# A change to a kernel

A Trainium2 kernel in raw Bass. Each change is traced through the code before it is run; then its result is given, and at the end why.

## The inputs

From the reference program:

~~~python
D_MODEL = 1024
BATCH = 1
SEQ = 256
DEPTH = 2
GRID_W = 64
CTX_LEN = 256
FNET_GROUPS = 4
FNET_CH = 64
D_FNET = FNET_GROUPS * FNET_CH
MLA_HEADS = 6
MLA_Q_RANK = 256
MLA_KV_RANK = 128
MLA_NOPE = 64
MLA_ROPE = 32
MLA_QK = MLA_NOPE + MLA_ROPE
MLA_V = 64
SWA_HEADS = 6
SWA_KV_HEADS = 2
SWA_HEAD_DIM = 64
WINDOW = 128
BLOCK = 128
Q_BLOCK = 128
D_MIX = D_FNET + MLA_HEADS * MLA_V + SWA_HEADS * SWA_HEAD_DIM
IN_SIZES = (D_FNET, MLA_Q_RANK, MLA_KV_RANK, MLA_ROPE,
            SWA_HEADS * SWA_HEAD_DIM, SWA_KV_HEADS * SWA_HEAD_DIM, SWA_KV_HEADS * SWA_HEAD_DIM)
D_IN = sum(IN_SIZES)
IN_SPLITS = tuple(int(v) for v in np.cumsum(IN_SIZES)[:-1])
N_EXPERTS = 16
N_EXPERT_GROUPS = 4
EXPERTS_PER_GROUP = N_EXPERTS // N_EXPERT_GROUPS
TOP_K = 2
D_EXPERT = 512
ROPE_THETA = 10000.0
EPS = 1e-6
kernel_name = "hybrid_dit_fnet_mla_swa_moe"
~~~

The reference program's inputs, by name, type and shape:

~~~text
x: float32 [1, 256, 1024]
c: float32 [1, 1024]
ctx: float32 [1, 256, 1024]
c_ctx: float32 [1024]
ada_w: float32 [2, 1024, 6144]
ada_b: float32 [2, 6144]
norm1_g: float32 [2, 1024]
norm2_g: float32 [2, 1024]
w_in: float32 [2, 1024, 1312]
fnet_w: float32 [2, 4, 64, 64]
mla_cq_g: float32 [2, 256]
mla_ckv_g: float32 [2, 128]
mla_w_uq: float32 [2, 256, 576]
mla_w_uk: float32 [2, 128, 384]
mla_w_uv: float32 [2, 128, 384]
mla_q_g: float32 [2, 96]
mla_k_g: float32 [2, 96]
swa_q_g: float32 [2, 64]
swa_k_g: float32 [2, 64]
swa_sink: float32 [2, 6]
w_out: float32 [2, 1024, 1024]
router_w: float32 [1024, 16]
router_b: float32 [16]
exp_w_gate: float32 [2, 16, 1024, 512]
exp_w_up: float32 [2, 16, 1024, 512]
exp_w_down: float32 [2, 16, 512, 1024]
~~~

## The kernel

This version passes the check below. Parts that the changes do not touch are left out, as marked.

~~~python
from contextlib import ExitStack
import concourse.bass as bass
from concourse import mybir
F32 = mybir.dt.float32
F32R = mybir.dt.float32r
BF16 = mybir.dt.bfloat16
F16 = mybir.dt.float16
I32 = mybir.dt.int32
ALU = mybir.AluOpType
ACT = mybir.ActivationFunctionType
AX = mybir.AxisListType
P = 128
D = 1024
KT = D // P
# ... lines 15 to 19 left out
NH, QKD, HD, KVH = 6, 96, 64, 2
# ... lines 21 to 37 left out
CONST_W = 2001
N_SMALL = 14
B_ID, B_MASK, B_TRI, B_ONE = 0, 128, 640, 768
CONST_B = 896
G_CQ, G_CKV, G_MQ, G_MK, G_SQ, G_SK, G_W = 0, 256, 384, 480, 576, 640, 704
class Stage:
    def __init__(self, sem, items=()):
        self.sem = sem
# ... lines 46 to 71 left out
def build(nc, x, c, ctx, c_ctx, ada_w, ada_b, norm1_g, norm2_g, w_in, fnet_w, mla_cq_g, mla_ckv_g,
          mla_w_uq, mla_w_uk, mla_w_uv, mla_q_g, mla_k_g, swa_q_g, swa_k_g, swa_sink, w_out, router_w,
          router_b, exp_w_gate, exp_w_up, exp_w_down, consts, consts_b, out):
    es = ExitStack()
    def sem(name):
        return es.enter_context(nc.semaphore(name))
# ... lines 78 to 85 left out
    cst = sb("cst", [P, CONST_W])
    cstb = sb("cstb", [P, CONST_B], BF16)
# ... lines 88 to 93 left out
    rwf = sb("rwf", [P, KT, NE])
    rw = sb("rw", [P, KT, 2, NE], F32R)
    rb = sb("rb", [P, NE])
# ... lines 97 to 102 left out
    KIB = 1024
# ... lines 104 to 106 left out
    def at(name, off, shape, dt=F32):
        return nc.alloc_sbuf_tensor_at(name, shape, dt, offset=r_base + off)
    xs = at("xs", 0, [P, NTILES, D])
    gb = at("gb", 16 * KIB, [P, 2, D])
    xn = at("xn", 24 * KIB, [P, 2, D])
    hg = at("hg", 24 * KIB, [P, 2, D])
    s_act = at("s_act", 32 * KIB, [P, 512])
    a_act = at("a_act", 34 * KIB, [P, 512])
    at_hi = at("at_hi", 36 * KIB, [P, 4, P], F32R)
    at_lo = at("at_lo", 38 * KIB, [P, 4, P], F32R)
    yb = at("yb", 40 * KIB, [P, 2, D])
    otmp = at("otmp", 40 * KIB, [P, 2, CHUNK])
    junk = at("junk", 44 * KIB, [P, D])
    gain2 = at("gain2", 32 * KIB, [P, D])
    hgt_hi = at("hgt_hi", 48 * KIB, [P, 2, KT, P], F32R)
    hgt_lo = at("hgt_lo", 56 * KIB, [P, 2, KT, P], F32R)
    ab = at("ab", 48 * KIB, [P, 2, 2, D])
    yy = at("yy", 48 * KIB, [P, 2, 2, D])
    rt_off = 64 * KIB
# ... lines 126 to 137 left out
    pair = at("pair", 34 * KIB, [P, 16, 4, 4])
    pair2 = at("pair2", 35 * KIB, [P, 16, 4, 4])
# ... lines 140 to 147 left out
    gres = rt("gres", [P, 4, NE])
    posm = rt("posm", [P, 4, NE], F16, 2)
    posf = rt("posf", [P, 4, NE])
    iota16 = rt("iota16", [P, P], F16, 2)
    pay = rt("pay", [P, 4, NE, 8], BF16, 2)
    oh = at("oh", 32 * KIB, [P, 2, 4, P], BF16)
    info = rt("info", [P, NE, 8])
    tokf = rt("tokf", [P, NE])
    oobf = rt("oobf", [P, NE])
    gate_s = rt("gate_s", [P, NE])
    idxg = rt("idxg", [P, NE], I32)
    idxs = rt("idxs", [P, NE], I32)
    cur_g = rt("cur_g", [P, 2], I32)
    cur_s = rt("cur_s", [P, 2], I32)
    most = rt("most", [P, 1], I32)
    info_o = rt("info_o", [P, 8])
    calc_o = rt("calc_o", [P, 4])
    idx_o = rt("idx_o", [P, 2], I32)
    tick = rt("tick", [P, 1])
    c_raw = at("c_raw", 64 * KIB, [P, KT, 2])
    c_act = at("c_act", 64 * KIB + 64, [P, KT, 2])
    comb = at("comb", 64 * KIB + 128, [4, P])
    c_st = at("c_st", 65 * KIB, [P, KT, P], F32R)
    rowp = at("rowp", 32 * KIB, [4, 2, 512])
    row2 = at("row2", 36 * KIB, [2, ROWS, 512])
    cb_raw = at("cb_raw", 60 * KIB, [P, CONST_B])
    pr = at("pr", 0, [P, NTILES, D_IN])
    o = NTILES * D_IN * 4
    qk0 = at("qk0", o, [P, 2 * NH, QKD]); o += 2 * NH * QKD * 4
    sq = at("sq", o, [P, 2 * NH * QKD]); o += 2 * NH * QKD * 4
    cn0 = at("cn0", o, [P, 384])
    o += 384 * 4
    ct0 = at("ct0", o, [P, 3, P]); o += 384 * 4
    kdup = at("kdup", o, [P, 2, 2, HD]); o += 256 * 4
    qt_m = at("qt_m", o, [QKD, NH, 256]); o += NH * 256 * 4
    qt_s = at("qt_s", o, [P, 3, 256]); o += 3 * 256 * 4
    kt_m = at("kt_m", o, [QKD, NH, 512]); o += NH * 512 * 4
    kt_s = at("kt_s", o, [P, KVH, 512]); o += KVH * 512 * 4
    qk = [qk0, at("qk1", o, [P, 2 * NH, QKD])]
    cn = [cn0, at("cn1", o + 4608, [P, 384])]
    ct = [ct0, at("ct1", o + 6144, [P, 3, P])]
    pb = at("pb", o, [P, 2, 512]); o += 1024 * 4
    ptb = at("ptb", o, [P, 2, 4, 256]); o += 2048 * 4
    fab = at("fab", o - 4096, [P, 2, 2, 256])
    turn_tmp = at("turn_tmp", o - 4096, [P, 512])
    mx = at("mx", o, [P, 2]); o += 32
    nb = at("nb", o, [P, 2]); o += 32
    sm = at("sm", o, [P, 2]); o += 32
    esk = at("esk", o, [P, 2]); o += 32
    assert o <= REGION, o
    ada_d = nc.dram_tensor("ada_rows", (2, DEPTH * 6 * D), F32).ap()
    h2_d = nc.dram_tensor("h2_rows", (NTILES * P, D), F32).ap()
    y_d = nc.dram_tensor("y_rows", (NTILES * P * 2, D), F32).ap()
    x_d = nc.dram_tensor("x_rows", (SEQ, D), F32).ap()
    identf = cst[:, C_ID:C_ID + P]
    identb = cstb[:, B_ID:B_ID + P]
    dft = cst[:, C_DFT:C_DFT + 1024].rearrange("p (k n) -> p k n", k=2)
    chan = cst[:, C_CHAN:C_CHAN + 256].rearrange("p (s n) -> p s n", s=2)
    rope = cst[:, C_ROPE:C_ROPE + 384].rearrange("p (t n) -> p t n", t=2)
# ... lines 207 to 212 stand in the diff
    setup_dve, setup_act = sem("setup_dve"), sem("setup_act")
    dve_chain, act_chain, pool_chain = sem("dve_chain"), sem("act_chain"), sem("pool_chain")
    ada_copied, ada_comb, ada_row = sem("ada_copied"), sem("ada_comb"), sem("ada_row")
    ada_bias_in = sem("ada_bias_in")
    ada_stored = [sem(f"ada_stored{i}") for i in range(ROWS)]
    ab_in, gb_in = sem("ab_in"), sem("gb_in")
    norms = [(l, w) for l in L for w in (1, 2)]
    def norm_bank(l, w):
        return 4 if (l, w) == (0, 1) else 0
    def norm_tiles(l, w):
        return [2, 3, 0, 1] if w == 1 else out_tiles(l)
    tile_items = [(l, w, t) for l, w in norms for t in norm_tiles(l, w)]
    ab_ready = Stage(sem("ab_ready"), norms)
    sumsq = Stage(sem("sumsq"), tile_items)
    mean_ready = Stage(sem("mean_ready"), tile_items)
    rstd_ready = Stage(sem("rstd_ready"), tile_items)
    h_scaled = Stage(sem("h_scaled"), tile_items)
    h_ready = Stage(sem("h_ready"), tile_items)
    ht_full = Stage(sem("ht_full"), tile_items)
    ht_hi = Stage(sem("ht_hi"), tile_items)
    ht_split = Stage(sem("ht_split"), tile_items)
# ... lines 234 to 264 left out
        Stage(sem(n), units) for n in ("s_full", "nb_ready", "exp_done", "p_norm", "pt_full", "pt_copied"))
# ... lines 266 to 285 left out
        sem(n) for n in ("lg_full", "aff_ready", "msk_ready", "pos_full", "info_full", "idx_ready"))
# ... lines 287 to 290 left out
        sem(n) for n in ("silu_done", "a_ready", "ta_full", "at_hi_done", "at_split"))
    y_ready, tg_full, hgt_hi_done, hgt_split, cur_g_ready, cur_s_ready = (
        sem(n) for n in ("y_ready", "tg_full", "hgt_hi_done", "hgt_split", "cur_g_ready", "cur_s_ready"))
# ... lines 294 to 297 left out
    x_stored = sem("x_stored")
    def layer_sems(name):
        return [sem(f"{name}_{l}") for l in L]
    v_turn, v_oh, v_info, v_idx, v_step, v_gathered, v_scattered = (layer_sems(n) for n in (
        "v_turn", "v_oh", "v_info", "v_idx", "v_step", "v_gathered", "v_scattered"))
    v_rows_full, v_rows_hi, v_rows_lo, v_silu, v_act, v_act_full, v_act_hi, v_act_lo, v_y = (layer_sems(n) for n in (
        "v_rows_full", "v_rows_hi", "v_rows_lo", "v_silu", "v_act", "v_act_full", "v_act_hi", "v_act_lo", "v_y"))
    v_landed = [[sem(f"v_landed{j}_{l}") for j in range(SPL)] for l in L]
    v_hi, v_lo, v_used, v_shift = (layer_sems(n) for n in ("v_hi", "v_lo", "v_used", "v_shift"))
    def more_rounds(l):
        return len(out_tiles(l)) * P // SLOTS - 1
    def overflow(eng, l, one_round, each=None):
        eng.wait_ge(idx_ready, 2 * l + 2)
        biggest = eng.value_load(most[0:1, 0:1], min_val=0, max_val=NTILES * P)
        with eng.If(biggest > SLOTS):
            with eng.Fori(0, more_rounds(l)) as c:
                if each is not None:
                    each(c)
                with eng.Fori(0, NE) as e:
                    n = c * NE + e
                    eng.wait_ge(v_turn[l], n + 1)
                    if each is not None:
# ... lines 320 to 326 stand in the diff
            n[0] += 1
            ins.then_inc(s, 1)
            eng.wait_ge(s, n[0])
        return link
    def load_unit(sp, u, src, i=None, width=512):
        if u >= RAW:
            sp.wait_ge(w_lo, plus(u - RAW + 1, 12, i))
        sp.dma_start(raw[u % RAW][:, :, 0:width], src).then_inc(w_landed[u % RAW], 16)
    def split_hi(act, u, i=None, width=512):
        act.wait_ge(w_landed[u % RAW], plus(16 * (u // RAW + 1), 48, i))
        if u >= SPL:
            act.wait_ge(w_used, plus(u - SPL + 1, 12, i))
        nc.scalar.activation(whi[u % SPL][:, :, 0:width], raw[u % RAW][:, :, 0:width], ACT.Copy).then_inc(w_hi, 1)
    def split_lo(dve, u, i=None, width=512):
        dve.wait_ge(w_hi, plus(u + 1, 12, i))
        nc.vector.tensor_tensor(wlo[u % SPL][:, :, 0:width], raw[u % RAW][:, :, 0:width],
                                whi[u % SPL][:, :, 0:width].bitcast(F32), ALU.subtract).then_inc(w_lo, 1)
    def await_unit(pe, u, i=None):
        pe.wait_ge(w_lo, plus(u + 1, 12, i))
    def product3(out_, hi, lo, whi_, wlo_, first, last):
        nc.tensor.matmul(out_, hi, whi_, start=first, stop=False)
        nc.tensor.matmul(out_, hi, wlo_, start=False, stop=False)
# ... lines 349 to 356 left out
    def out_src(l, ch, kh):
        return w_out[l].rearrange("(kh kk p) n -> kh p kk n", kh=2, p=P)[kh][:, :, ch * 512:(ch + 1) * 512]
    def e_src(w, l, e, part):
        we = w[l][bass.ds(e, 1)]
        if part < 2:
            return we.rearrange("e (kh kk p) n -> kh p (e kk) n", kh=2, p=P)[part]
        return we.rearrange("e (kk p) n -> p (e kk) n", p=P)[:, :, (part - 2) * 512:(part - 1) * 512]
    def after_turn(l, e):
        return u_exp(l) + 6 * e + 4
    def e_base(l, e_s):
        return u_exp(l) + (0 if e_s == 0 else 4 + 6 * (e_s - 1))
    def ada_first(eng, body):
        body(0, None)
        with eng.Fori(0, 2) as i:
            body(ADA_BODY, i)
    def ada_last(eng, body):
        body(3 * ADA_BODY, None)
    def ab_src(s, l, k):
        off = (l * 6 + k) * D
        return ada_d[s, off:off + D].partition_broadcast(P)
    def row_bc(v, l, n):
        return v[l, 0:n].partition_broadcast(P)
# ... lines 379 to 396 stand in the diff
            for ch in range(3):
                for kh in range(2):
                    load_unit(sp, u_in(l) + 2 * ch + kh, in_src(l, ch, kh), width=IN_WIDTH[ch])
            for ch in range(2):
                for kh in range(2):
                    load_unit(sp, u_out(l) + 2 * ch + kh, out_src(l, ch, kh))
            def turn(e, e_s, i, first=False):
                b = e_base(l, e_s)
                for kh in range(2):
                    load_unit(sp, b + kh, e_src(exp_w_gate, l, e, kh), i)
                n = 2
                if not first:
                    for ch in range(2):
                        load_unit(sp, b + 2 + ch, e_src(exp_w_down, l, e - 1, 2 + ch), i)
                    n = 4
                for kh in range(2):
                    load_unit(sp, b + n + kh, e_src(exp_w_up, l, e, kh), i)
            turn(0, 0, None, True)
            with sp.Fori(0, 7) as i:
                turn(i * 2 + 1, 1, i)
                turn(i * 2 + 2, 2, i)
            turn(15, 15, None)
            for ch in range(2):
                load_unit(sp, e_base(l, 16) + ch, e_src(exp_w_down, l, 15, 2 + ch))
            def one_round(e, n):
                for j in range(EXP_UNITS):
                    if j >= SPL:
                        sp.wait_ge(v_lo[l], n * EXP_UNITS + (j - SPL + 1))
                    w = (exp_w_gate, exp_w_up, exp_w_down)[j // 2]
                    sp.dma_start(raw[j % SPL][:], e_src(w, l, e, j % 2 + 2 * (j >= 4))).then_inc(v_landed[l][j % SPL], 16)
            overflow(sp, l, one_round)
    @block.tensor
    def _(pe):
        def ada(g0, i):
            for j in range(ADA_BODY):
                g = g0 + j
                if g >= 2:
                    pe.wait_ge(ada_copied, plus(g - 1, ADA_BODY, i))
                for kh in range(2):
                    u = 2 * g + kh
                    await_unit(pe, u, i)
                    for kk in range(4):
                        k = 4 * kh + kk
                        nc.tensor.matmul(ps[:, g % 2, :], c_st[:, k, :], whi[u % SPL][:, kk, :], start=k == 0, stop=False)
                        mm = nc.tensor.matmul(ps[:, g % 2, :], c_st[:, k, :], wlo[u % SPL][:, kk, :], start=False, stop=k == KT - 1)
                    mm.then_inc(w_used, 1)
# ... lines 443 to 448 stand in the diff
            nc.tensor.matmul(ps[:, 2 + g % 2, :], comb[:], rowp[0:4, g % 2, :],
                             start=True, stop=True).then_inc(ada_comb, 1)
        def norm(l, w):
            tiles = norm_tiles(l, w)
            if w == 2:
                pe.wait_ge(op_scaled.sem, op_scaled.after((l, 1, tiles[-1])))
            elif l:
                pe.wait_ge(y_ready, NE * l)
            for n, t in enumerate(tiles):
                pe.wait_ge(h_ready.sem, h_ready.after((l, w, t)))
                if n >= 2:
                    pe.wait_ge(ht_split.sem, ht_split.after((l, w, tiles[n - 2])))
                for k in range(KT):
                    mm = nc.tensor.transpose(ps[:, norm_bank(l, w) + 2 * (n % 2) + k // 4, k % 4 * P:(k % 4 + 1) * P],
                                             xn[:, n % 2, k * P:(k + 1) * P], identf)
                mm.then_inc(ht_full.sem, 1)
                if w == 2 and n:
                    logits(l, tiles[n - 1])
            if w == 2:
                logits(l, tiles[-1]).then_inc(lg_full, 1)
        def logits(l, t):
            pe.wait_ge(ht_split.sem, ht_split.after((l, 2, t)))
            for k in range(KT):
                for part in (t_hi, t_lo):
                    mm = nc.tensor.matmul(ps[:, 4, t * 2 * NE:(t + 1) * 2 * NE], part[:, k, t * P:(t + 1) * P],
                                          rw[:, k, :, :].rearrange("p a e -> p (a e)"), start=k == 0 and part is t_hi,
# ... lines 475 to 636 left out
        def route(l):
# ... lines 638 to 640 left out
            for t in range(nt + 1):
                last = min(t, nt - 1)
                for t2 in range(last + 1):
                    mm = nc.tensor.matmul(ps[:, 5, t * NE:(t + 1) * NE], cstb[:, (B_TRI if t2 == t else B_ONE):][:, 0:P],
# ... lines 645 to 684 left out
        def experts(l):
# ... lines 686 to 710 left out
            def one_round(e, n):
# ... lines 712 to 717 left out
                pe.wait_ge(v_gathered[l], n * 16 + 16)
                for k in range(KT):
                    mm = nc.tensor.transpose(ps[:, k // 4, k % 4 * P:(k % 4 + 1) * P], hg[:, 0, k * P:(k + 1) * P], identf)
                mm.then_inc(v_rows_full[l], 1)
                pe.wait_ge(v_rows_lo[l], n + 1)
                for j in range(4):
                    pe.wait_ge(v_lo[l], n * EXP_UNITS + (j + 1))
                    for kk in range(4):
                        k = 4 * (j % 2) + kk
                        mm = product3(ps[:, 2 + j // 2, :], hgt_hi[:, 0, k, :], hgt_lo[:, 0, k, :],
                                      whi[j % SPL][:, kk, :], wlo[j % SPL][:, kk, :], k == 0, k == KT - 1)
                    mm.then_inc(v_used[l], 1)
                pe.wait_ge(v_act[l], n + 1)
                for k in range(4):
                    mm = nc.tensor.transpose(ps[:, 4, k * P:(k + 1) * P], a_act[:, k * P:(k + 1) * P], identf)
                mm.then_inc(v_act_full[l], 1)
                pe.wait_ge(v_act_lo[l], n + 1)
                for j in range(4, EXP_UNITS):
                    pe.wait_ge(v_lo[l], n * EXP_UNITS + (j + 1))
                    for k in range(4):
                        mm = product3(ps[:, 1 + j, :], at_hi[:, k, :], at_lo[:, k, :],
# ... lines 739 to 748 stand in the diff
            if l:
                norm(l, 1)
            in_proj(l)
            channel_mix(l)
            for s in [1, 0]:
                for part in (prep_first, prep_last):
                    for t in (2 * s, 2 * s + 1):
                        part(l, t)
                if s in jobs(l):
                    fourier(l, s)
                    attend(l, s)
            out_proj(l)
            norm(l, 2)
            route(l)
            experts(l)
    @block.scalar
    def _(act):
        link = make_chain(act, act_chain)
        def ada(g0, i):
            for j in range(ADA_BODY):
                g = g0 + j
                for kh in range(2):
                    split_hi(act, 2 * g + kh, i)
                if g:
                    copy_rows(g - 1, i)
        def copy_rows(g, i):
            act.wait_ge(w_used, plus(2 * g + 2, 12, i))
# ... lines 776 to 786 stand in the diff
                act.wait_ge(x_in, 32)
            for n, t in enumerate(tiles):
                if w == 2:
                    act.wait_ge(x_upd.sem, x_upd.after((l, 1, t)))
                elif l:
                    act.wait_ge(x_fin.sem, x_fin.after((l - 1, t)))
                if n:
                    act.wait_ge(sumsq.sem, sumsq.after((l, w, tiles[n - 1])))
                nc.scalar.activation(junk[:], xs[:, t, :], ACT.Square, accum_out=ss[:, t:t + 1]).then_inc(sumsq.sem, 1)
            if w == 2:
                act.wait_ge(w_used, u_out(l) + OUT_UNITS)
            for t in tiles:
                act.wait_ge(ht_full.sem, ht_full.after((l, w, t)))
                b = norm_bank(l, w) + 2 * (tiles.index(t) % 2)
                nc.scalar.activation(t_hi[:, :, t * P:(t + 1) * P],
                                     ps[:, b:b + 2, :].rearrange("p b (k t) -> p (b k) t", t=P), ACT.Copy).then_inc(ht_hi.sem, 1)
        def in_proj(l):
            if l:
                act.wait_ge(x_stored, 32)
            for ch in range(3):
                for kh in range(2):
                    split_hi(act, u_in(l) + 2 * ch + kh, width=IN_WIDTH[ch])
# ... lines 809 to 815 left out
        def evacuate(l, ch):
            n = IN_WIDTH[ch]
            for t in in_tiles(l, ch):
                if t >= XT:
                    await_p(act, l, ch, t)
                    nc.scalar.activation(pr[:, t, ch * 512:ch * 512 + n], ps[:, (4 if ch % 2 == 0 else 0) + t, 0:n],
                                         ACT.Copy).then_inc(p_act.sem, 1)
# ... lines 823 to 825 left out
        def copy(out_, in_):
            return nc.scalar.activation(out_, in_, ACT.Copy)
        def square(out_, in_, **kw):
            return nc.scalar.activation(out_, in_, ACT.Square, **kw)
        def prep_squares(l, t):
# ... lines 831 to 834 left out
            else:
                act.wait_ge(setup_dve, 3)
# ... lines 837 to 843 left out
        def prep_heads(l, t):
# ... lines 845 to 852 left out
            if q:
                for n in range(2):
                    b = take((l, t, f"q{n}"))
                    src = ps[:, b, 0:288]
                    square(sq[:, n * 288:(n + 1) * 288], src)
                    copy(qk[par][:, 3 * n:3 * n + 3, :], src.rearrange("p (h d) -> p h d", d=QKD)).then_inc(ring_free.sem, 1)
# ... lines 859 to 863 left out
            src = ps[:, b, 0:384].rearrange("p (h d) -> p h d", d=HD)
            square(sqk[:, :, 0:HD], src).then_inc(qk_squares.sem, 1)
            copy(qk[par][:, NH:2 * NH, 0:HD], src).then_inc(ring_free.sem, 1)
# ... lines 867 to 872 left out
        def prep_turned(l, t):
# ... lines 874 to 876 left out
            for what, dst, at_ in (("tq", qt_m, cols), ("tk", kt_m, keys)):
                if what == "tq" and not q:
                    continue
                for n in range(2):
                    b = take((l, t, f"{what}{n}"))
                    h1 = min(4 * n + 4, NH)
                    copy(dst[:, 4 * n:h1, at_], ps[0:QKD, b, 0:(h1 - 4 * n) * P].rearrange("p (h t) -> p h t", t=P)).then_inc(ring_free.sem, 1)
# ... lines 884 to 888 left out
        def fourier(l, s):
            for ch in range(2):
                b = take((l, s, f"f{ch}"))
                nc.scalar.activation(fab[:, ch, :, :].rearrange("p a t -> p (a t)"), ps[:, b, :], ACT.Copy).then_inc(ring_free.sem, 1)
            b = take((l, s, "fy"))
            src = ps[:, b, :].rearrange("p (c t) -> p c t", c=2)
            nc.scalar.activation(t_hi[:, 0:2, s * 256:(s + 1) * 256], src, ACT.Copy).then_inc(fmix_hi.sem, 1)
            nc.scalar.activation(fab[:, 0, :, :], src, ACT.Copy).then_inc(ring_free.sem, 1)
        def attend(l, s):
# ... lines 898 to 915 left out
            def copy_probs(n):
# ... lines 917 to 921 left out
                nc.scalar.activation(ptb[:, h % 2, 0:nk, q * P:(q + 1) * P],
                                     ps[:, 6 + unit_pos[u] % 2, 0:nk * P].rearrange("p (k t) -> p k t", t=P),
                                     ACT.Copy).then_inc(pt_copied.sem, 1)
            def mixed(h):
# ... lines 926 to 928 left out
                nc.scalar.activation(t_hi[r:r + 64, row // P, s * 256:(s + 1) * 256], ps[r:r + 64, 2 + h % 2, 0:256], ACT.Copy).then_inc(mix_hi.sem, 1)
# ... lines 930 to 945 left out
        def experts(l):
            def rows_hi(e, par, i):
# ... lines 948 to 950 left out
                nc.scalar.activation(hgt_hi[:, par, :, :], ps[:, 0:2, :].rearrange("p b (k t) -> p (b k) t", t=P),
                                     ACT.Copy).then_inc(hgt_hi_done, 1)
            def act_hi(e, i):
                act.wait_ge(ta_full, plus(l * NE + e + 1, 2, i))
                act.wait_ge(w_used, plus(after_turn(l, e) - 2, 12, i))
                nc.scalar.activation(at_hi[:], ps[:, 4, :].rearrange("p (k t) -> p k t", t=P), ACT.Copy).then_inc(at_hi_done, 1)
# ... lines 957 to 961 left out
            def gated(e, par, b, i, ei):
# ... lines 963 to 965 left out
                for ch in range(2):
                    y = nc.scalar.activation(yb[:, par, ch * 512:(ch + 1) * 512], ps[:, 5 + ch, :], ACT.Copy,
# ... lines 968 to 995 left out
            gated(NE - 1, 1, b, None, NE - 1)
            def one_round(e, n):
                def hi(j):
                    act.wait_ge(v_landed[l][j % SPL], n * 32 + (16 + 16 * (j // SPL)))
                    if j >= SPL:
                        act.wait_ge(v_used[l], n * EXP_UNITS + (j - SPL + 1))
                    nc.scalar.activation(whi[j % SPL][:], raw[j % SPL][:], ACT.Copy).then_inc(v_hi[l], 1)
                for j in range(SPL):
                    hi(j)
                act.wait_ge(v_rows_full[l], n + 1)
                nc.scalar.activation(hgt_hi[:, 0, :, :], ps[:, 0:2, :].rearrange("p b (k t) -> p (b k) t", t=P),
                                     ACT.Copy).then_inc(v_rows_hi[l], 1)
                act.wait_ge(v_used[l], n * EXP_UNITS + 2)
                nc.scalar.activation(s_act[:], ps[:, 2, :], ACT.Silu).then_inc(v_silu[l], 1)
                for j in range(SPL, EXP_UNITS):
                    hi(j)
                act.wait_ge(v_act_full[l], n + 1)
                nc.scalar.activation(at_hi[:], ps[:, 4, :].rearrange("p (k t) -> p k t", t=P), ACT.Copy).then_inc(v_act_hi[l], 1)
                act.wait_ge(v_used[l], n * EXP_UNITS + EXP_UNITS)
                for ch in range(2):
                    y = nc.scalar.activation(yb[:, 0, ch * 512:(ch + 1) * 512], ps[:, 5 + ch, :], ACT.Copy, scale=calc_o[:, 2:3])
# ... lines 1017 to 1022 stand in the diff
        for l in L:
            if l:
                norm(l, 1)
            in_proj(l)
            act.wait_ge(ring_full.sem, ring_full.after((l, "m")))
            nc.scalar.activation(mch[:].rearrange("p a b n -> p (a b n)"), ps[:, ring_pos[(l, "m")] % 3, :], ACT.Copy).then_inc(ring_free.sem, 1)
            for s in [1, 0]:
                for part in (prep_squares, prep_root, prep_heads, prep_head_root, prep_turned):
                    for t in (2 * s, 2 * s + 1):
                        part(l, t)
                if s in jobs(l):
                    fourier(l, s)
                    attend(l, s)
            out_proj(l)
            norm(l, 2)
            route(l)
            experts(l)
    @block.vector
    def _(dve):
        link = make_chain(dve, dve_chain)
        v = nc.vector
# ... lines 1044 to 1052 stand in the diff
                g = g0 + j
                for kh in range(2):
                    split_lo(dve, 2 * g + kh, i)
                if g >= 2:
                    take_row(g - 2, i)
        def take_row(g, i):
            dve.wait_ge(ada_comb, plus(g + 1, ADA_BODY, i))
            if g >= ROWS:
                dve.wait_ge(ada_stored[g % ROWS], plus(16 * (g // ROWS), 16 * ADA_BODY // ROWS, i))
            v.tensor_copy(row2[:, g % ROWS, :], ps[0:2, 2 + g % 2, :]).then_inc(ada_row, 1)
        def norm(l, w):
            tiles = norm_tiles(l, w)
            dve.wait_ge(ab_in, 80 * (ab_ready.after((l, w))))
            for s in range(2):
                r = v.scalar_tensor_tensor(out=ab[:, s, 0, :], in0=ab[:, s, 0, :], scalar=1.0, in1=gb[:, 0, :] if w == 1 else gain2[:],
                                           op0=ALU.add, op1=ALU.mult)
            r.then_inc(ab_ready.sem, 1)
            dve.wait_ge(ab_ready.sem, ab_ready.after((l, w)))
            for t in tiles:
                dve.wait_ge(sumsq.sem, sumsq.after((l, w, t)))
                v.tensor_scalar(ms[:, t:t + 1], ss[:, t:t + 1], 1.0 / D, EPS, ALU.mult, ALU.add).then_inc(mean_ready.sem, 1)
            if w == 2:
# ... lines 1075 to 1085 left out
            def rest(n):
# ... lines 1087 to 1090 left out
                v.tensor_tensor(t_lo[:, :, sl], ps[:, b:b + 2, :].rearrange("p b (k t) -> p (b k) t", t=P),
                                t_hi[:, :, sl].bitcast(F32), ALU.subtract).then_inc(ht_split.sem, 1)
# ... lines 1093 to 1128 left out
        def mean(par, c0, c1):
            a = ss2[:, par, c0:c1]
            link(v.tensor_tensor(a, a, cst[:, C_INVN + c0:C_INVN + c1], ALU.mult))
            return v.tensor_tensor(a, a, cst[:, C_INVN + 22 + c0:C_INVN + 22 + c1], ALU.add)
# ... lines 1133 to 1195 left out
        def fourier(l, s):
# ... lines 1197 to 1199 left out
            v.tensor_tensor(t_lo[:, 0:2, sl], fab[:, 0, :, :], t_hi[:, 0:2, sl].bitcast(F32), ALU.subtract).then_inc(fmix_lo.sem, 1)
        def attend(l, s):
# ... lines 1202 to 1224 left out
            def mixed(h):
# ... lines 1226 to 1229 left out
                v.tensor_tensor(t_lo[r:r + 64, row // P, sl], ps[r:r + 64, 2 + h % 2, 0:256],
                                t_hi[r:r + 64, row // P, sl].bitcast(F32), ALU.subtract).then_inc(mix_lo.sem, 1)
# ... lines 1232 to 1253 left out
        def route(l):
# ... lines 1255 to 1268 left out
            def ranks(vals, n, out_):
# ... lines 1270 to 1272 left out
                lt = cst[:, C_LT:C_LT + 16]
# ... lines 1274 to 1280 left out
            link(v.tensor_tensor(se, af, rb[:].unsqueeze(1).to_broadcast([P, nt, NE]), ALU.add))
# ... lines 1282 to 1285 left out
            link(v.tensor_tensor(p1, p1, cst[:, C_DIAG:C_DIAG + 16].unsqueeze(1).to_broadcast([P, ng, 16]), ALU.add))
# ... lines 1287 to 1304 left out
            link(v.tensor_tensor(gr, ga, py[:, :, :, 4], ALU.subtract))
            link(v.tensor_copy(py[:, :, :, 5], gr))
            link(v.tensor_tensor(gr, gr, py[:, :, :, 5], ALU.subtract))
# ... lines 1308 to 1311 left out
            v.tensor_copy(py[:, :, :, 1].rearrange("p t e -> p t e"),
                          cst[:, C_TOK:C_TOK + 1].unsqueeze(2).to_broadcast([P, nt, NE]))
            link(v.tensor_copy(iota16[:], cst[:, C_IOTA:C_IOTA + P]))
# ... lines 1315 to 1339 left out
        def experts(l):
            def rows_lo(e, par, i):
                dve.wait_ge(hgt_hi_done, plus(l * NE + e + 1, 2, i))
                v.tensor_tensor(hgt_lo[:, par, :, :], ps[:, 0:2, :].rearrange("p b (k t) -> p (b k) t", t=P),
                                hgt_hi[:, par, :, :].bitcast(F32), ALU.subtract).then_inc(hgt_split, 1)
            def act_lo(e, i):
                dve.wait_ge(at_hi_done, plus(l * NE + e + 1, 2, i))
                v.tensor_tensor(at_lo[:], ps[:, 4, :].rearrange("p (k t) -> p k t", t=P), at_hi[:].bitcast(F32),
                                ALU.subtract).then_inc(at_split, 1)
# ... lines 1349 to 1385 left out
            def one_round(e, n):
# ... lines 1387 to 1389 left out
                def lo(j):
                    dve.wait_ge(v_hi[l], n * EXP_UNITS + (j + 1))
                    v.tensor_tensor(wlo[j % SPL][:], raw[j % SPL][:], whi[j % SPL][:].bitcast(F32), ALU.subtract).then_inc(v_lo[l], 1)
# ... lines 1393 to 1402 left out
                step(v.scalar_tensor_tensor(out=calc_o[:, 1:2], in0=calc_o[:, 1:2], scalar=2.0, in1=info_o[:, 2:3],
                                            op0=ALU.mult, op1=ALU.add), 4)
                v.tensor_tensor(idx_o[:, 1:2], calc_o[:, 1:2], calc_o[:, 0:1], ALU.add).then_inc(v_idx[l], 1)
                for j in range(SPL):
                    lo(j)
                dve.wait_ge(v_rows_hi[l], n + 1)
                v.tensor_tensor(hgt_lo[:, 0, :, :], ps[:, 0:2, :].rearrange("p b (k t) -> p (b k) t", t=P),
                                hgt_hi[:, 0, :, :].bitcast(F32), ALU.subtract).then_inc(v_rows_lo[l], 1)
                for j in range(SPL, EXP_UNITS):
                    lo(j)
                dve.wait_ge(v_silu[l], n + 1)
                dve.wait_ge(v_used[l], n * EXP_UNITS + 4)
                v.tensor_tensor(a_act[:], s_act[:], ps[:, 3, :], ALU.mult).then_inc(v_act[l], 1)
                dve.wait_ge(v_act_hi[l], n + 1)
                v.tensor_tensor(at_lo[:], ps[:, 4, :].rearrange("p (k t) -> p k t", t=P), at_hi[:].bitcast(F32),
                                ALU.subtract).then_inc(v_act_lo[l], 1)
            overflow(dve, l, one_round, further)
        def finish(l):
            dve.wait_ge(gb_in, 32 * (2 * l + 2))
            for n, t in enumerate(out_tiles(l)):
                f = fin_items.index((l, t))
                dve.wait_ge(y_in[f % 2], 16 * (f // 2 + 1))
# ... lines 1425 to 1430 stand in the diff
        take_row(2 * ADA_CHUNKS - 1, None)
        for l in L:
            if l:
                norm(l, 1)
            in_proj(l)
            dve.wait_ge(small_in, 16 * N_SMALL * (l + 1))
            link(v.tensor_scalar(sinks[:, 1, :], sinks[:, 0, :], -1.0, None, ALU.mult))
            kg = gains[:, G_MK:G_MK + HD]
            link(v.tensor_tensor(kg, kg, gains[:, G_MQ:G_MQ + HD], ALU.mult))
            for s in [1, 0]:
                ta, tb = 2 * s, 2 * s + 1
                for part, t in ((prep_mean, ta), (prep_mean, tb), (prep_latents, ta), (prep_latents, tb),
                                (prep_windowed, ta), (prep_twice, ta), (prep_head_mean, ta), (prep_heads, ta),
                                (prep_windowed, tb), (prep_head_mean, tb), (prep_heads, tb), (prep_twice, tb)):
                    part(l, t)
                if s in jobs(l):
                    fourier(l, s)
                    attend(l, s)
            out_proj(l)
            norm(l, 2)
            route(l)
            experts(l)
            finish(l)
    @block.gpsimd
    def _(pool):
        link = make_chain(pool, pool_chain)
        g_ = nc.gpsimd
        def bound(last, e, i):
            return last if i is None else plus(e, 2, i) | last
        pool.dma_start(xs[:, 0:XT, :], x[0].rearrange("(t p) d -> p t d", p=P)).then_inc(x_in, 16)
        pool.dma_start(xs[:, XT:, :], ctx[0].rearrange("(t p) d -> p t d", p=P)).then_inc(x_in, 16)
        def load_small(l):
            def get(dst, src):
                pool.dma_start(dst, src).then_inc(small_in, 16)
            get(w_uq[:], mla_w_uq[l].rearrange("(k p) n -> p k n", p=P))
            get(w_ukv[:, 0, :], mla_w_uk[l])
            get(w_ukv[:, 1, :], mla_w_uv[l])
            for g0, g1, src in ((G_CQ, G_CKV, mla_cq_g), (G_CKV, G_MQ, mla_ckv_g), (G_MQ, G_MK, mla_q_g),
                                (G_MK, G_SQ, mla_k_g), (G_SQ, G_SK, swa_q_g), (G_SK, G_W, swa_k_g)):
                get(gains[:, g0:g1], row_bc(src, l, g1 - g0))
            get(sinks[:, 0, :], row_bc(swa_sink, l, NH))
# ... lines 1472 to 1479 stand in the diff
            with pool.Fori(0, count) as i:
                for r in range(ROWS):
                    g = r + ROWS * n
                    pool.wait_ge(ada_row, plus(g + 1, ROWS, i))
                    pool.dma_start(ada_d[:, bass.ds(plus(g * CHUNK, ROWS * CHUNK, i), CHUNK)], row2[:, r, :],
                                   accum_op=ALU.add).then_inc(ada_stored[r], 16)
        def load_ab(l, w):
            k = 3 * (w - 1)
            for s in range(2):
                pool.dma_start(ab[:, s, 0, :], ab_src(s, l, k + 1)).then_inc(ab_in, 16)
                pool.dma_start(ab[:, s, 1, :], ab_src(s, l, k)).then_inc(ab_in, 16)
        def load_gain(l, w):
            if w == 1:
                pool.dma_start(gb[:, 0, :], row_bc(norm1_g, l, D)).then_inc(ab_in, 16)
            else:
                pool.dma_start(gain2[:], row_bc(norm2_g, l, D)).then_inc(ab_in, 16)
        def load_gates(l, w):
            for s in range(2):
                pool.dma_start(gb[:, s, :], ab_src(s, l, 3 * w - 1)).then_inc(gb_in, 16)
        def norm(l, w):
            for n, t in enumerate(norm_tiles(l, w)):
# ... lines 1501 to 1515 left out
            pool.wait_ge(cur_g_ready, plus(l * NE + e + 1, 2, i))
            g_.indirect_dma_start(out=hg[:, par, :], out_offset=None, in_=h2_d,
                                  in_offset=bass.IndirectOffsetOnAxis(ap=cur_g[:, par:par + 1], axis=0),
                                  bounds_check=bound(NTILES * P - 1, e, i), oob_is_err=False).then_inc(gathered[par], 16)
        def scatter(l, e, i):
            par = e % 2
            pool.wait_ge(y_ready, plus(l * NE + e + 1, 2, i))
            if l or e >= 2 or i is not None:
                pool.wait_ge(scattered[par], plus(16 * (l * 8 + e // 2), 16, i))
            g_.tensor_copy(cur_s[:, par:par + 1], idxs[:, bass.ds(plus(e, 2, i), 1)]).then_inc(cur_s_ready, 1)
            pool.wait_ge(cur_s_ready, plus(l * NE + e + 1, 2, i))
            g_.indirect_dma_start(out=y_d, out_offset=bass.IndirectOffsetOnAxis(ap=cur_s[:, par:par + 1], axis=0),
                                  in_=yb[:, par, :], in_offset=None,
                                  bounds_check=bound(2 * NTILES * P - 1, e, i), oob_is_err=False).then_inc(scattered[par], 16)
        rounds = ADA_CHUNKS // ROWS
        done = (3 * ADA_BODY - 2) // ROWS
        pool.wait_ge(ada_bias_in, 32)
        ada_rows(0, rounds)
        for r in range(ROWS):
            pool.wait_ge(ada_stored[r], 16 * rounds)
        load_ab(0, 1)
        load_gain(0, 1)
# ... lines 1538 to 1543 stand in the diff
            if l:
                pool.wait_ge(y_sum.sem, y_sum.after((l - 1, 1)))
                load_ab(l, 1)
                load_gain(l, 1)
                norm(l, 1)
            pool.wait_ge(mix_lo.sem, mix_lo.after((l, 0, 2 * NH - 1)))
            if l == 0:
                load_small(1)
                pool.dma_start(xs[:, XT:, :], ctx[0].rearrange("(t p) d -> p t d", p=P)).then_inc(x_in, 16)
                pool.dma_start(xs[:, 0:XT, :], x[0].rearrange("(t p) d -> p t d", p=P)).then_inc(x_in, 16)
            else:
                pool.dma_start(xs[:, 0:XT, :], x_d.rearrange("(t p) d -> p t d", p=P)).then_inc(x_in, 16)
            load_gates(l, 1)
            load_ab(l, 2)
            load_gain(l, 2)
            pool.wait_ge(x_in, (64, 80)[l])
            for ch in range(2):
                for t in out_tiles(l):
                    n = out_items.index((l, ch, t))
                    pool.wait_ge(op_scaled.sem, n + 1)
                    sl = slice(ch * 512, (ch + 1) * 512)
                    g_.tensor_tensor(xs[:, t, sl], xs[:, t, sl], otmp[:, n % 2, :], ALU.add).then_inc(x_upd.sem, 1)
# ... lines 1566 to 1604 left out
            for n, t in enumerate(tiles):
# ... lines 1606 to 1611 left out
                if t < XT:
                    dst = (x_d if l == 0 else out[0])[t * P:(t + 1) * P, :]
                    pool.dma_start(dst, xs[:, t, :]).then_inc(x_stored, 16)
        pool.wait_ge(x_stored, 64)
    es.close()
def shape_constants():
# ... lines 1618 to 1622 left out
    cst = np.zeros((P, CONST_W + P), np.float32)
    cst[:, C_ID:C_ID + P] = np.eye(P)
    ct_, st_ = dft_pair(SEQ)
    both = np.concatenate([ct_, st_], 1).reshape(2, P, 512)
    cst[:, C_DFT:C_DFT + 1024] = both.transpose(1, 0, 2).reshape(P, 1024)
    cc, sc = dft_pair(64)
    norm = 1.0 / np.sqrt(SEQ * 64)
    for n, m in enumerate((cc * norm, -sc * norm)):
        for g in range(2):
            cst[64 * g:64 * g + 64, C_CHAN + n * P + 64 * g:C_CHAN + n * P + 64 * g + 64] = m
# ... lines 1633 to 1643 left out
    cst[:, C_ROPE:C_ROPE + 384] = rope_.transpose(1, 0, 2).reshape(P, 384)
    cst[:, C_IOTA:C_IOTA + P] = np.arange(P)
    j, i = np.meshgrid(np.arange(4), np.arange(4), indexing="ij")
    cst[:, C_LT:C_LT + 16] = (i < j).reshape(-1)
    cst[:, C_DIAG:C_DIAG + 16] = np.where(i == j, -1e30, 0.0).reshape(-1)
    width = np.array([256, 128] + [HD] * 8 + [QKD] * 12, np.float64)
    query = np.array([False] * 2 + [True] * 6 + [False] * 2 + [True] * 6 + [False] * 6)
    cst[:, C_INVN:C_INVN + 22] = np.where(query, 1, 1 / width)
    cst[:, C_INVN + 22:C_INVN + 44] = np.where(query, width, 1) * EPS
    cst[:, C_HALF:C_HALF + 4] = -0.5
    cst[0:4, CONST_W:CONST_W + 2] = [[1, 0], [0, 1], [1, 0], [0, 1]]
    cst[:, C_TOK] = np.arange(P)
    cb = np.zeros((P, CONST_B), np.float32)
# ... lines 1657 to 1663 left out
    return cst, cb
_INS = ["x", "c", "ctx", "c_ctx", "ada_w", "ada_b", "norm1_g", "norm2_g", "w_in", "fnet_w", "mla_cq_g", "mla_ckv_g",
        "mla_w_uq", "mla_w_uk", "mla_w_uv", "mla_q_g", "mla_k_g", "swa_q_g", "swa_k_g", "swa_sink", "w_out",
        "router_w", "router_b", "exp_w_gate", "exp_w_up", "exp_w_down"]
def kernel(**inputs):
# ... lines 1669 to 1672 left out
    cst, cb = shape_constants()
    arrays, args = {}, []
    for name in _INS + ["consts", "consts_b"]:
        a = np.ascontiguousarray({"consts": cst, "consts_b": cb}.get(name, inputs.get(name)))
# ... lines 1677 to 1682 left out
~~~

## The check

Each version is built for the chip and then run in the instruction-level simulator with its race detector on. The run must end, and the outputs must be finite and agree with the reference within bounds. A version can fail by a data race, a semaphore race, a deadlock, NaN or inf, wrong values, a read of memory that it has not written, or a refusal by the build. The simulator fills memory that was never written with NaN and refuses most reads of bytes that still belong to an earlier tile. The race detector takes semaphore waits and drains, with what follows from them, as order. Queue order serves between TensorE's matmuls and transposes, except in the row-tile case below; on another engine it does not order a compute instruction's write after an earlier compute instruction's read, whatever the distance. It also counts as data races, when nothing orders them, two engines on one PSUM bank and 32-partition quadrant, reads included; two matmuls from different row tiles of one tiling mode into one bank and quadrant; and two Pool instructions in which different Q7 cores both read or both write the same 16 partitions, the cores being counted from each operand's start partition. A wait on an engine's compute instruction covers its earlier compute instructions. Most reads of SBUF or PSUM bytes last written under another tensor's name are refused, padding included.

## Change 1, to the kernel above

~~~diff
--- before.py
+++ after.py
@@ -207,6 +207,7 @@
     half = cst[:, C_HALF:C_HALF + 4]
     maskb = cstb[:, B_MASK:B_MASK + 512].rearrange("p (t n) -> p t n", t=2)
     L = range(DEPTH)
+    c_in = sem("c_in")
     const_in, small_in, x_in = sem("const_in"), sem("small_in"), sem("x_in")
     w_landed = [sem(f"w_landed{i}") for i in range(RAW)]
     w_hi, w_lo, w_used = sem("w_hi"), sem("w_lo"), sem("w_used")
@@ -320,7 +321,7 @@
                         eng.wait_ge(v_shift[l], c + 1)
                     one_round(e, n)
             eng.wait_ge(v_turn[l], more_rounds(l) * NE + 1)
-    N_CONST = 7
+    N_CONST = 5
     def make_chain(eng, s):
         n = [0]
         def link(ins):
@@ -379,18 +380,19 @@
     block = es.enter_context(nc.Block())
     @block.sync
     def _(sp):
-        sp.dma_start(cst[:], consts[:, 0:CONST_W]).then_inc(const_in, 16)
-        sp.dma_start(comb[:], consts[0:4, CONST_W:CONST_W + P]).then_inc(const_in, 16)
-        sp.dma_start(cb_raw[:], consts_b).then_inc(const_in, 16)
         with nc.allow_non_contiguous_dma(reason="two vectors, once"):
-            sp.dma_start(c_raw[:, :, 0:1], c.rearrange("a (k p) -> p k a", p=P)).then_inc(const_in, 16)
-            sp.dma_start(c_raw[:, :, 1:2], c_ctx.rearrange("(k p a) -> p k a", p=P, a=1)).then_inc(const_in, 16)
-        sp.dma_start(rwf[:], router_w.rearrange("(k p) e -> p k e", p=P)).then_inc(const_in, 16)
-        sp.dma_start(rb[:], router_b.partition_broadcast(P)).then_inc(const_in, 16)
+            sp.dma_start(c_raw[:, :, 0:1], c.rearrange("a (k p) -> p k a", p=P)).then_inc(c_in, 16)
+            sp.dma_start(c_raw[:, :, 1:2], c_ctx.rearrange("(k p a) -> p k a", p=P, a=1)).then_inc(c_in, 16)
+        def load_constants():
+            for dst, src in ((cst[:], consts[:, 0:CONST_W]), (comb[:], consts[0:4, CONST_W:CONST_W + P]), (cb_raw[:], consts_b),
+                             (rwf[:], router_w.rearrange("(k p) e -> p k e", p=P)), (rb[:], router_b.partition_broadcast(P))):
+                sp.dma_start(dst, src).then_inc(const_in, 16)
         def ada_loads(g, i):
             for j in range(ADA_BODY):
                 for kh in range(2):
                     load_unit(sp, 2 * (g + j) + kh, ada_src(g + j, i, kh), i)
+                if g + j == 0:
+                    load_constants()
         ada_first(sp, ada_loads)
         ada_last(sp, ada_loads)
         for l in L:
@@ -443,6 +445,8 @@
                 if g:
                     combine(g - 1, i)
         def combine(g, i):
+            if g == 0:
+                pe.wait_ge(const_in, 16 * N_CONST)
             pe.wait_ge(ada_copied, plus(g + 1, ADA_BODY, i))
             if g >= 2:
                 pe.wait_ge(ada_row, plus(g - 1, ADA_BODY, i))
@@ -739,10 +743,10 @@
                                       whi[j % SPL][:, k, :], wlo[j % SPL][:, k, :], k == 0, k == 3)
                     mm.then_inc(v_used[l], 1)
             overflow(pe, l, one_round)
-        pe.wait_ge(const_in, 16 * N_CONST)
-        pe.wait_ge(setup_dve, 5)
+        pe.wait_ge(setup_dve, 3)
         ada_first(pe, ada)
         norm(0, 1)
+        pe.wait_ge(setup_dve, 5)
         ada_last(pe, ada)
         combine(2 * ADA_CHUNKS - 1, None)
         for l in L:
@@ -776,11 +780,10 @@
             if g >= 2:
                 act.wait_ge(ada_comb, plus(g - 1, ADA_BODY, i))
             nc.scalar.activation(rowp[0:4, g % 2, :], ps[0:4, g % 2, :], ACT.Copy).then_inc(ada_copied, 1)
-        act.wait_ge(const_in, 16 * N_CONST)
+        act.wait_ge(c_in, 32)
         link(nc.scalar.activation(c_act[:], c_raw[:], ACT.Silu))
         act.wait_ge(setup_dve, 1)
         nc.scalar.activation(c_st[:, :, 0:2], c_act[:], ACT.Copy).then_inc(setup_act, 1)
-        nc.scalar.activation(rw[:, :, 0, :], rwf[:], ACT.Copy).then_inc(setup_act, 1)
         def norm(l, w):
             tiles = norm_tiles(l, w)
             if (l, w) == (0, 1):
@@ -1017,6 +1020,8 @@
                 y.then_inc(v_y[l], 1)
             overflow(act, l, one_round)
         ada_first(act, ada)
+        act.wait_ge(const_in, 16 * N_CONST)
+        nc.scalar.activation(rw[:, :, 0, :], rwf[:], ACT.Copy).then_inc(setup_act, 1)
         norm(0, 1)
         ada_last(act, ada)
         copy_rows(2 * ADA_CHUNKS - 1, None)
@@ -1044,9 +1049,7 @@
         nc.vector.memset(c_st[:].rearrange("p k n -> p (k n)").bitcast(F32), 0.0).then_inc(setup_dve, 1)
         v.memset(ss2[:], 1.0)
         v.memset(wbd[:], 0.0).then_inc(setup_dve, 1)
-        dve.wait_ge(setup_act, 2)
-        v.tensor_tensor(rw[:, :, 1, :], rwf[:], rw[:, :, 0, :].bitcast(F32), ALU.subtract).then_inc(setup_dve, 1)
-        v.tensor_copy(cstb[:], cb_raw[:]).then_inc(setup_dve, 1)
+        dve.wait_ge(setup_act, 1)
         v.tensor_tensor(c_st[:, :, 2:4], c_act[:], c_st[:, :, 0:2].bitcast(F32), ALU.subtract).then_inc(setup_dve, 1)
         def ada(g0, i):
             for j in range(ADA_BODY):
@@ -1425,6 +1428,9 @@
                 link(v.tensor_tensor(yy[:, f % 2, 0, :], yy[:, f % 2, 0, :], yy[:, f % 2, 1, :], ALU.add))
                 v.tensor_tensor(yy[:, f % 2, 0, :], yy[:, f % 2, 0, :], gb[:, stream(t), :], ALU.mult).then_inc(y_sum.sem, 1)
         ada_first(dve, ada)
+        dve.wait_ge(setup_act, 2)
+        v.tensor_tensor(rw[:, :, 1, :], rwf[:], rw[:, :, 0, :].bitcast(F32), ALU.subtract).then_inc(setup_dve, 1)
+        v.tensor_copy(cstb[:], cb_raw[:]).then_inc(setup_dve, 1)
         norm(0, 1)
         ada_last(dve, ada)
         take_row(2 * ADA_CHUNKS - 2, None)
@@ -1472,8 +1478,6 @@
             for n in range(4):
                 r = 64 * (n % 2)
                 get(wbd[r:r + 64, n // 2, r:r + 64], fnet_w[l, n])
-        pool.wait_ge(setup_dve, 2)
-        load_small(0)
         for n in range(2):
             pool.dma_start(ada_d[n:n + 1, :], ada_b.rearrange("(a l) n -> a (l n)", a=1)).then_inc(ada_bias_in, 16)
         def ada_rows(n, count):
@@ -1538,6 +1542,8 @@
         ada_rows(rounds, done - rounds)
         norm(0, 1)
         ada_rows(done, 2 * rounds - done)
+        pool.wait_ge(setup_dve, 2)
+        load_small(0)
         for l in L:
             for r in range(ROWS):
                 pool.wait_ge(ada_stored[r], 32 * rounds)
~~~

### Trace

1. The hunks, in order.
 - `c_in` is a new semaphore.
 - `N_CONST` goes from 7 to 5.
 - On the sync queue, the two `c_raw` loads come first and count on `c_in`. The loads of `cst`, `comb`, `cb_raw`, `rwf` and `rb` move into `load_constants()`, issued after the two weight units of `g + j == 0`.
 - In `combine`, g = 0 waits for `const_in`.
 - The PE start wait becomes `setup_dve` 3, and `setup_dve` 5 is waited after `norm(0, 1)`.
 - ACT starts on `c_in` 32. The `rw` high copy moves behind `ada_first`, with a `const_in` wait.
 - DVE waits `setup_act` 1, then writes `c_st[:, :, 2:4]`. The `rw` low part and the copy `cb_raw` to `cstb` move behind `ada_first(dve, ada)`.
 - On Pool, the wait for `setup_dve` 2 and `load_small(0)` move behind the last `ada_rows`.

2. `c_in`: two DMAs add 16 each, and ACT waits for 32, the full sum. No partial count is used. `const_in`: the tuple in `load_constants` has five entries, so the total is 80 = 16 * 5, and both waits ask for 80. `ada_loads` is traced with g = 0, then g = `ADA_BODY` inside the loop, then 3 * `ADA_BODY`, so `g + j == 0` holds once, at j = 0 of the unrolled first body. Closed.

3. Could the sync queue block before it issues the constants? Units 0 and 1 come first, and `load_unit` waits for `w_lo` only for u >= `RAW`. `ada_first` on ACT needs `c_in` and `setup_dve` 1, neither tied to `const_in`. No cycle forms here: PE's `combine(0)` waits for `const_in` after the constants have been issued unconditionally.

4. `setup_dve` counts: the `c_st` memset gives 1, the `wbd` memset 2, the `c_st` low part 3, the `rw` low part 4 and `cstb` 5. PE needs `c_st` complete for `ada`. At 3, the DVE write has finished. It waited for `setup_act` 1, which is ACT's write of `c_st[:, :, 0:2]`, and ACT itself waited for `setup_dve` 1, the memset. All three writes of `c_st` are ordered. ACT's printed `act.wait_ge(setup_dve, 3)` in `prep_squares` now means the `c_st` write, which still covers the `ss2` memset because that precedes count 2 on DVE. Closed.

5. `setup_act` counts: `c_st` high gives 1, `rw` high gives 2. DVE waits for 2 before reading `rwf` and `rw[:, :, 0, :]`, and ACT waited for `const_in` 80 before the second increment, so `rwf` and `cb_raw` have landed when DVE reads them. PE waits for `setup_dve` 5 after `norm(0, 1)`, before the logits use `rw` and the routing uses `cstb`. `norm(0, 1)` on PE uses `identf` from `cst`, and `combine(0)` already waited for `const_in`. `comb` is first read there too. Closed.

6. The moved copy reads `cb_raw`, which is `at("cb_raw", 60 * KIB, [P, CONST_B])`: 896 * 4 = 3584 bytes, at 61440 to 65024 of the region. Who else uses those bytes? `ab` is `at("ab", 48 * KIB, [P, 2, 2, D])`: 16384 bytes, 49152 to 65536. `ab[:, 1, 1, :]` starts at 49152 + 3 * 4096 = 61440 and ends at 65536. It covers all of `cb_raw`. `load_ab(0, 1)` writes it with `pool.dma_start(ab[:, s, 1, :], ab_src(s, l, k))` at s = 1. Is that DMA held until DVE has read `cb_raw`?

7. The sizes: each layer has 6 * 1024 / 512 = 12 chunks, so `ADA_CHUNKS` is 12 and the 24 chunks run as four bodies of `ADA_BODY` = 6, which agrees with the per-trip step of 12 units. `ada_first` covers g = 0 to 5, 6 to 11 and 12 to 17.

8. Pool before `load_ab(0, 1)`: `ada_rows(0, rounds)` with `rounds = ADA_CHUNKS // ROWS` stores g = 0 to 11, whatever `ROWS` is. Its largest wait is `ada_row` >= 12. Then come `ada_stored[r]` >= 16 * rounds and `load_ab(0, 1)`. The 12th increment of `ada_row` is `take_row(11)`, which DVE runs from `if g >= 2: take_row(g - 2, i)` at g = 13. That is the second chunk of the last trip of `ada_first`.

9. DVE after that: g = 14, 15, 16, 17 each need two `split_lo` and a `take_row`. Only then come `dve.wait_ge(setup_act, 2)`, the `rw` low part and `v.tensor_copy(cstb[:], cb_raw[:])`. So the read of `cb_raw` sits after increment 16 of `ada_row`, while the DMA is released by increment 12. Pool's only printed `setup_dve` wait now stands after `norm(0, 1)` and asks for 2, so it gives nothing for increment 5.

10. Is the opposite order present, the DMA before the copy? Its completion is counted on `ab_in`. DVE waits for `ab_in` inside `norm(0, 1)`, after the copy. `ab_in` orders neither direction, so the two accesses to bytes 61440 to 65024 likely race. In the old code the copy stood before `ada(0)`, so `ada_row` increments implied it.

11. What would the values be? The remaining four chunks need eight 1 MiB weight units, several microseconds each by the rates the Trainium skill gives in its DMA page, so the `ab` load probably lands first and the copy would read shift rows instead of masks. That would also be a read of bytes written under another name. It is a consequence of the same late copy.

12. `load_small(0)`: it still waits for `setup_dve` 2, so the `wbd` memset precedes the DMA into it. The loads add 16 * `N_SMALL` once, and DVE waits for that before reading `gains` and `sinks`. Pool's preceding `ada_rows` need only `ada_row` up to 24, from the two trailing `take_row` calls on DVE before its layer loop. No cycle with the small loads appears. Addresses of the small tensors are in omitted lines, but nothing printed puts them in conflict.

13. Weighing: semaphore totals and engine order for `c_st`, `rw`, `comb` and `cst` hold. The fault is the late read of `cb_raw` against the DMA write of `ab[:, 1, 1, :]`. A refusal of the read as another tensor's bytes is the rival label at the same instruction. The forecast is a data race in SBUF.

Verdict before the run: it fails with a data race (chance of passing: 4 in 100).

### Result

The version read memory that it had not written, or went out of bounds.

~~~text
RuntimeError: Attempt to read data for sbuf tensor cb_raw_102 (id: 89) accessed memory that's potentially conflicting with
  - ab_63 (line 108, 
~~~

## Trying a fix

Steps 6 to 9 found this fault. The message refuses the read of `cb_raw_102` because `ab_63` conflicts; the text is cut after "line 108". A repair must finish the `cstb` copy before `take_row(11)` releases `load_ab(0, 1)`; holding Pool there instead would likely starve `take_row` of `ada_stored`.

~~~diff
--- before.py
+++ after.py
@@ -1057,4 +1057,7 @@
                 for kh in range(2):
                     split_lo(dve, 2 * g + kh, i)
+                if g == 1:
+                    dve.wait_ge(const_in, 16 * N_CONST)
+                    v.tensor_copy(cstb[:], cb_raw[:]).then_inc(setup_dve, 1)
                 if g >= 2:
                     take_row(g - 2, i)
@@ -1431,5 +1434,4 @@
         dve.wait_ge(setup_act, 2)
         v.tensor_tensor(rw[:, :, 1, :], rwf[:], rw[:, :, 0, :].bitcast(F32), ALU.subtract).then_inc(setup_dve, 1)
-        v.tensor_copy(cstb[:], cb_raw[:]).then_inc(setup_dve, 1)
         norm(0, 1)
         ada_last(dve, ada)
~~~

The copy now precedes every `ada_row` increment, so the wait of Pool for twelve of them covers it. It runs once, at g = 1 of the unrolled body, after `const_in` 80, whose loads are issued behind unit 1 without needing later DVE work. `setup_dve` still totals 5, with `cstb` as 4 and the `rw` low part as 5. The remaining risk is a left-out wait or a hazard from the late `load_small(0)`, which the first message could hide. Chance of passing: 84 in 100.

The patched version passed the check.

The pass confirms that the copy at g = 1 removes the fault, and with it the late read that a chip would meet, though the patched version was not run on a chip. "A repair must finish the `cstb` copy before `take_row(11)`" is too strong: keeping `cb_raw` off the bytes of `ab` is another place to mend. Starving `take_row` rests on the left-out `ROWS`. In exchange, DVE now waits for all five constant loads at g = 1.

## Why change 1 failed

The deciding rule is the stated check: most reads of SBUF or PSUM bytes last written under another tensor's name are refused, and so is this copy's. In the passing kernel the copy stood before the first `ada` body, so every `ada_row` increment implied it.

A chip could be harmed too (not run): no semaphore orders the copy before the DMA, so `cstb` could take adaLN rows in place of masks and identity.

The trace in hindsight. Steps 6 to 9 reach the real cause, and their counts hold. The slip starts in step 10, which looks only at `ab_in` for an order of the DMA before the copy; step 13 then forecasts "a data race in SBUF" and calls the ownership refusal "the rival label". Step 11 had already found that the `ab` load "probably lands first" and that this "would also be a read of bytes written under another name", yet treated it as a mere consequence. The weighing assumed, without checking, that the order was missing in both directions. `take_row(15)` pointed the other way: before the copy it waits on `ada_stored` for a store that Pool issues behind `load_ab(0, 1)` on the same queue. Step 8's "whatever `ROWS` is" holds only where `ROWS` divides `ADA_CHUNKS`. Step 3 leaves out a tie to `const_in`: from g = 2 on, `copy_rows` on ACT waits for `ada_comb`, which PE raises only after the `const_in` wait in `combine(0)`. Its conclusion stands, because the constants are issued behind units 0 and 1, before any of that work is needed. In step 12 the order of the small loads stands, and the pass of the patched version, which keeps `load_small(0)` late, agrees with it.

To carry over. When a read of a setup buffer is moved later, list the tensors placed over its bytes and find which semaphore value releases their first writer. If that writer is ordered before the read, expect a refusal over another tensor's bytes, not a race.
